# A change to a kernel

A Trainium2 kernel in raw Bass. Each change is traced through the code before it is run; then its result is given, and at the end why.

## The inputs

From the reference program:

~~~python
D_MODEL = 1024
BATCH = 1
SEQ = 512
DEPTH = 2
N_MIXERS = 2
N_NSA_LAYERS = (DEPTH + N_MIXERS - 1) // N_MIXERS
N_SSD_LAYERS = DEPTH // N_MIXERS
NSA_HEADS = 16
NSA_HEAD_DIM = 64
NSA_KV_GROUPS = 4
NSA_HEADS_PER_GROUP = NSA_HEADS // NSA_KV_GROUPS
COMP_BLOCK = 32
COMP_STRIDE = 16
COMP_HIDDEN = 256
SEL_BLOCK = 64
N_SELECT = 16
N_LOCAL_BLOCKS = 2
WINDOW = 512
N_BRANCHES = 3
WIN_Q_BLOCK = 128
SEL_Q_BLOCK = 16
NSA_Q_DIM = NSA_HEADS * NSA_HEAD_DIM
NSA_KV_DIM = NSA_KV_GROUPS * NSA_HEAD_DIM
NSA_PROJ_DIM = NSA_Q_DIM + 2 * N_BRANCHES * NSA_KV_DIM + NSA_HEADS * N_BRANCHES
SSD_EXPAND = 2
SSD_D_INNER = SSD_EXPAND * D_MODEL
SSD_HEAD_DIM = 64
SSD_HEADS = SSD_D_INNER // SSD_HEAD_DIM
SSD_GROUPS = 4
SSD_STATE = 128
SSD_CONV = 4
SSD_CHUNK = 128
SSD_CONV_DIM = SSD_D_INNER + 2 * SSD_GROUPS * SSD_STATE
SSD_PROJ_DIM = SSD_D_INNER + SSD_CONV_DIM + SSD_HEADS
FFN_HIDDEN = 2816
FFN_CONV = 3
RMS_EPS = 1e-6
NEG_INF = -1e30
SEL_FORCE = 1e9
DEPTH_2 = 1
CHUNK = 64
def setup_inputs(seed=0):
    out = dict(first_inputs(seed))
    for name, value in second_inputs(seed + 1).items():
        if name != "x":
            out[name + "_2"] = value
    return out
def setup_inputs(seed=0):
    import zlib
    import numpy as np
    out = dict(_drawn_inputs(seed))
    spreads = {}
    factors = {'ssd_conv_b': 3.601, 'ssd_d': 3.685, 'ada_b_2': 3.679, 'norm_gains_2': 8.0}
    for name, (base, spread) in spreads.items():
        noise = np.random.default_rng([zlib.crc32(name.encode()), seed]).standard_normal(out[name].shape)
        drawn = base * np.exp(spread * noise) if base else spread * noise
        out[name] = __import__('jax').numpy.asarray(drawn.astype(out[name].dtype))
    for name, factor in factors.items():
        out[name] = (out[name] * factor).astype(out[name].dtype)
    return out
~~~

## The kernel

This version passes the check below. Parts that the changes do not touch are left out, as marked.

~~~python
from contextlib import ExitStack
import numpy as np
import concourse.bass as bass
from concourse import mybir
F32 = mybir.dt.float32
F32R = mybir.dt.float32r
ALU = mybir.AluOpType
ACT = mybir.ActivationFunctionType
AX = mybir.AxisListType
P = 128
S = 512
NT = S // P
D = 1024
KD = D // P
# ... lines 15 to 17 left out
HD = 64
NQ = 8
NC = (S - 32) // 16 + 1
SH = 32
CH = 24
# ... lines 23 to 38 left out
RAWS = 3
# ... lines 40 to 47 left out
START, TILES, PARTS, FIRST = {}, {}, {}, {}
# ... lines 49 to 58 left out
    START[_name], TILES[_name], PARTS[_name], FIRST[_name] = len(PANELS), _n, _parts, _lead
# ... lines 60 to 108 left out
def made(g):
    return sum(1 for k in range(g + 1) if k not in PAIRED)
# ... lines 111 to 174 left out
COL = {}
_n = 0
for _name, _k in PARAMS:
    COL[_name] = _n
    _n += _k
NPAR = _n
# ... lines 181 to 216 left out
class Chain:
    def __init__(self, eng, sem):
        self.eng, self.sem, self.n, self.off = eng, sem, 0, 0
    def __call__(self, ins):
        ins.then_inc(self.sem, 1)
        self.n += 1
        return self.n + self.off
    def wait(self, value=None):
        self.eng.wait_ge(self.sem, self.n + self.off if value is None else value)
def build(nc, w8, w22, xT, params, heads, w_cmp, w_ada, out):
    with ExitStack() as ctx:
        def sem(name):
            return ctx.enter_context(nc.semaphore(name))
        base = [16512]
        def sb(name, shape, dt=F32, at=None):
            size = 4 * int(np.prod(shape[1:]))
            size = (size + 31) // 32 * 32
            if at is None:
                at = base[0]
                base[0] += size
            assert at + size <= 229344, (name, at + size)
            t = nc.alloc_sbuf_tensor_at(name, shape, dt, offset=at)
            where[name] = at
            return t
        where = {}
        h = sb("h", [P, KD, S])
        raw = [sb(f"raw{k}", [P, D]) for k in range(RAWS)]
# ... lines 244 to 249 left out
        ident = sb("ident", [P, P])
        ones = sb("ones", [P, P])
        par = sb("par", [P, NPAR])
# ... lines 253 to 258 left out
        def at(kb):
            return arena + int(kb * 1024)
# ... lines 261 to 294 left out
        vz = sb("vz", [P, NT, 4, HD], F32, where["sqr"])
        ptc = sb("ptc", [P, 2, 2, P], F32, where["ssum"])
        gt = sb("gt", [P, S], F32, where["tmp"])
        w_gate = sb("w_gate", [P, KD, 64], F32, at(120.25))
        sel2 = sb("sel2", [P, 48], F32, at(122.5))
        hg = sb("hg", [P, 2, 4, 32], F32, where["tmp"] + 2048)
# ... lines 301 to 303 left out
        cv = sb("cv", [P, CH, S], F32, at(32))
        zb = sb("zb", [P, NZ, S], F32, at(80))
        yhi = sb("yhi", [P, NZ, S], F32R, at(48))
        ylo = sb("ylo", [P, NZ, S], F32R, at(16))
        xdt = sb("xdt", [P, SH, HD], F32, at(0))
        xdec = sb("xdec", [P, SH, HD], F32, at(8))
        state = sb("state", [P, SH, HD], F32, at(16))
# ... lines 311 to 317 stand in the diff
                sb("xbuf2", [P, S], F32, at(124.25)), sb("xbuf3", [P, S], F32, at(127.25))]
        cum_t = sb("cum_t", [SH, NT, P], F32, at(127.25))
        exp_t = sb("exp_t", [SH, NT, P], F32, at(124.25))
        spad = sb("spad", [P, UP], F32, at(116))
# ... lines 322 to 327 left out
        acs = sb("acs", [P, 3, NT, SH], F32, at(122.25))
# ... lines 329 to 346 left out
        wsum = sb("wsum", [P, 4, S], F32, at(112))
        raw.append(sb("raw_more", [P, D], F32, at(120)))
        u2 = sb("u2", [P, 2, S // 2], F32, at(124))
        u3 = sb("u3", [P, S // 2], F32, at(126))
# ... lines 351 to 356 stand in the diff
        stat_ps, bc_ps = bank[5], bank[4]
        s_raw = [sem(f"raw_landed{k}") for k in range(RAWS + 1)]
        s_x = [sem(f"x_tile_landed{k}") for k in range(KD)]
        s_first = sem("first_half_panel_landed")
# ... lines 361 to 366 left out
        s_lo = sem("weight_lo_made")
# ... lines 368 to 435 left out
        s_xd = sem("x_dt_made")
# ... lines 437 to 439 left out
        s_dec = sem("decays_made")
        s_xdec = sem("x_decayed")
        s_cb = sem("cb_made")
        s_cbk = sem("cb_kept")
        s_rows = sem("cumsum_rows_kept")
        s_erows = sem("cumsum_row_exps")
        s_stored = sem("cumsum_rows_stored")
        s_row = [sem(f"cumsum_row_spread{k}") for k in range(4)]
        s_xrow = [sem(f"exp_row_spread{k}") for k in range(4)]
# ... lines 449 to 455 stand in the diff
        s_gq = sem("group_squares_made")
        s_gs = sem("group_sums_made")
        s_gn = sem("group_norm_steps")
        s_gr = sem("group_roots_made")
        s_gb = sem("group_rstd_spread")
        s_yk = sem("y_kept")
        s_st = sem("state_products")
# ... lines 463 to 477 left out
        def col(name, k=0, rows=P):
            c = COL[name] + k
            return par[0:rows, c:c + 1]
        block = ctx.enter_context(nc.Block())
        def segs(U):
            if U // 2 == 1:
                return xbuf[U][:, :]
# ... lines 485 to 490 stand in the diff
            return bank[4 + n % 2]
        def quarter(x, s):
            t, qt = step_of(s)
# ... lines 494 to 506 left out
        def gates_of(t):
            at_ = 24 * (t // 4) + 3 * (t % 4)
            return slice(at_, at_ + 13, 12)
# ... lines 510 to 537 left out
        def hid_hi_free(eng, k):
            if k < 4:
                eng.wait_ge(s_pe, made(PAIR0["UP3"] - 1))
# ... lines 541 to 550 left out
        def _(sp):
            sp.dma_start(par[:, 0:64], params[:, 0:64]).then_inc(s_gain, 16)
            def load(g):
                src, at_, off, nb = PANELS[g]
                k, held = RAW_OF[g], RAW_BEFORE[g]
                if held in PAIRED:
                    name, n, row = PAIRED[held]
                    sp.wait_ge(s_ulo, unit_made(name, n, "A22" if row else "A12"))
                    sp.wait_ge(s_wsum, sums_done(name, n, 3 if row else 4))
                elif held is not None:
                    sp.wait_ge(s_lo, made(held))
                if held is not None:
                    sp.wait_ge(s_raw[k], 16 * RAW_NTH[g])
                panel_of = (w8 if src == "w8" else w22)[at_][:, off * P:(off + nb) * P]
                sp.dma_start(raw[k][:, 0:nb * P], panel_of).then_inc(s_raw[k], 16)
            def load_ada(n):
                if n >= ADA_RING:
                    sp.wait_ge(s_ada_w[n % ADA_RING], 16 * (n // ADA_RING))
                    sp.wait_ge(s_ada_k, n - ADA_RING + 1)
                sp.dma_start(ada_w[:, n % ADA_RING, :], w_ada[n // KD, n % KD])\
                    .then_inc(s_ada_w[n % ADA_RING], 16)
            def load_tokens(j):
                sp.dma_start(h[:, j, :], xT[:, j, :]).then_inc(s_x[j], 16)
            def store_rows(rows, tile, made, n):
                sp.wait_ge(made, 1)
                sp.dma_start(rows.rearrange("c h t -> h c t"), tile[:, :, :]).then_inc(s_stored, 16)
                sp.wait_ge(s_stored, 16 * n)
            def row_of(rows, U):
                return rows[U // 8, 4 * (U % 8):4 * (U % 8) + 4, :].rearrange("h t -> (h t)")\
                    .unsqueeze(0).to_broadcast([P, S])
            def spread_row(U):
                if U >= 4:
                    sp.wait_ge(s_rl, U - 3)
                sp.dma_start(rowb[U % 4][:, :], row_of(cum_rows, U)).then_inc(s_row[U % 4], 16)
            def spread_exp_row(U):
                sp.wait_ge(s_y, U - 3)
                sp.dma_start(xbuf[U % 4][:, :], row_of(exp_rows, U)).then_inc(s_xrow[U % 4], 16)
            def scan_rows(first, last):
                for U in range(first, last):
                    if U < 8 * NT:
                        spread_row(U)
                    if U == 10:
                        sp.wait_ge(s_cv, 40)
                    if U >= 10:
                        spread_exp_row(U - 2)
            sp.dma_start(raw[0][:, 0:D // 2], w8[0][:, 0:D // 2]).then_inc(s_first, 16)
            load_tokens(1)
            sp.dma_start(raw[0][:, D // 2:D], w8[0][:, D // 2:D]).then_inc(s_raw[0], 16)
            for j in (3, 5, 7):
                load_tokens(j)
            for g, j in ((1, 3), (2, 5)):
                sp.wait_ge(s_x[j], 16)
                load(g)
            sp.wait_ge(s_x[KD - 1], 16)
            sp.dma_start(par[:, 64:NPAR], params[:, 64:NPAR]).then_inc(s_in, 16)
            sp.dma_start(pos_t[:, :], params[:, NPAR:NPAR + NPOS]).then_inc(s_in, 16)
            scan_at = START["SSD_OUT"]
            for g in range(RAWS, TOTAL):
                load(g)
                if g == START["SSD_IN"] + 8:
                    sp.wait_ge(s_pe, START["SSD_IN"])
                    sp.dma_start(hpar[:, 0:2, :].rearrange("p a h -> p (a h)"), heads.to_broadcast([P, 2 * SH]))\
                        .then_inc(s_heads, 16)
# ... lines 614 to 624 stand in the diff
                        sp.wait_ge(s_pe, START[name])
                        for n in (2 * k, 2 * k + 1):
                            load_ada(KD * ADA_HALF * half + n)
            at_ = RES["DOWN3"]
            for j in range(KD):
                sp.wait_ge(s_h, at_ + j + 1)
                sp.dma_start(out[:, j, cols_of(HEAD)], h[:, j, cols_of(HEAD)]).then_inc(s_out, 16)
            for j in range(KD):
                if j % 2:
                    sp.wait_ge(s_hd, j // 2 + 1)
                else:
                    sp.wait_ge(s_h, at_ + KD + j // 2 + 1)
                sp.dma_start(out[:, j, cols_of(TAIL)], h[:, j, cols_of(TAIL)]).then_inc(s_out, 16)
            sp.wait_ge(s_out, 16 * 16)
        @block.gpsimd
        def _(pool):
            chain = Chain(pool, s_pool)
            chain(pool.memset(small[:, 30:31], 0.0))
            chain(pool.memset(ident[:, :], 0.0))
# ... lines 644 to 648 left out
            chain(pool.memset(usum[:, :], 1.0))
            chain.wait()
            chain(pool.affine_select(out=usum[:, :], in_=usum[:, :], compare_op=ALU.is_ge, fill=0.0,
                                     base=0, pattern=[[1, P]], channel_multiplier=-1))
            chain(pool.affine_select(out=ident[:, :], in_=ident[:, :], compare_op=ALU.not_equal, fill=1.0,
# ... lines 654 to 660 left out
            chain.wait()
            pool.memset(eps, EPS).then_inc(s_const, 1)
            def add_update(name, half, js=range(KD)):
                for j in js:
                    pool.wait_ge(s_add, RES[name] + KD * half + j + 1)
                    hs = cols_of(half)
                    pool.tensor_tensor(h[:, j, hs], tmp[:, j % 2, hs], h[:, j, hs], ALU.add).then_inc(s_h, 1)
# ... lines 668 to 672 left out
            def weight_sums(name):
                for n in range(PAIRS[name]):
                    gate = PAIR0[name] + 2 * n
                    a1, a2 = raw[RAW_OF[gate]], raw[RAW_OF[gate + 1]]
# ... lines 677 to 681 left out
                    pool.tensor_tensor(s1, a2[:, 0:S], a2[:, S:2 * S], ALU.add).then_inc(s_wsum, 1)
# ... lines 683 to 689 left out
            def decay_state(G):
                c, hs = G // 4, slice(8 * (G % 4), 8 * (G % 4) + 8)
                pool.wait_ge(s_y, 2 * G + 2)
                pool.wait_ge(s_stk, G - 4 + 1)
                pool.tensor_tensor(state[:, hs, :], state[:, hs, :],
# ... lines 695 to 707 stand in the diff
                for U in (2 * G, 2 * G + 1) if c else ():
                    pool.wait_ge(s_xrow[U % 4], 16 * ((U - 8) // 4 + 1))
# ... lines 710 to 716 stand in the diff
            for name in ("SSD_OUT", "DOWN2", "CONV_OUT"):
                add_update(name, HEAD)
                add_update(name, TAIL)
            weight_sums("UP3")
# ... lines 721 to 723 left out
        def _(pe):
            def token_sums(to, src, half, first, last):
                for t in tiles_of(half):
                    mm = pe.matmul(to[:, t:t + 1], src[:, t * P:(t + 1) * P], ones[:, 0:1],
                                   start=first and t == tiles_of(half)[0], stop=last, skip_group_check=True)
# ... lines 729 to 746 left out
            def spread(q, half):
                pe.wait_ge(s_rt, NORM[q, half])
                for t in tiles_of(half):
                    mm = pe.matmul(bc_bank(q)[:, t * P:(t + 1) * P], rt[:, t:t + 1].to_broadcast([P, P]), ident[:, :],
# ... lines 751 to 772 left out
            def pair_product(name, n, what, role):
# ... lines 774 to 778 left out
                for kb in range(4):
# ... lines 780 to 787 left out
                    pe.matmul(to, whi[w][:, cols], x_hi, start=what in ("P1", "P5") and kb == 0, stop=False,
                              skip_group_check=True)
# ... lines 790 to 822 left out
            def project_in(name, q, freed, between=(), in_head=(), third=None):
                def tile_free(t):
                    pe.wait_ge(s_lo, made(panel(name, t)))
# ... lines 826 to 864 left out
            def project_out(name, hi, lo, q, freed, skip=0, only=None, ada=None, between=(), in_tail=()):
# ... lines 866 to 879 left out
                def whole_part(t, p):
                    k = panel(name, t, p) - START[name]
                    pe.wait_ge(s_lo, made(panel(name, t, p)))
# ... lines 883 to 889 left out
                def lead_block(t, p, kb):
                    if kb == 0:
                        pe.wait_ge(s_lo, made(panel(name, t, p)))
# ... lines 893 to 996 left out
            pe.wait_ge(s_lo, GATES + 1)
# ... lines 998 to 1086 left out
            def filler(i):
                for c, kb in FILLER.get(i, ()):
                    if kb == 0:
                        pe.wait_ge(s_lo, c + 1)
# ... lines 1091 to 1130 left out
            def cumulate_rows():
                pe.wait_ge(s_dtk, 1)
                for c in range(NT):
                    mm = pe.matmul(bank[5][0:SH, c * P:(c + 1) * P], dtk[:, c, 1, :], usum[:, :],
                                   start=True, stop=True)
                mm.then_inc(s_ac, 1)
            def cumulate():
                pe.wait_ge(s_rows, 1)
                for c in range(NT):
                    pe.transpose(bank[5][:, c * SH:(c + 1) * SH], cum_t[:, c, :], ident[0:SH, 0:SH])
# ... lines 1141 to 1145 left out
            def turn_b(c):
                if c:
                    pe.wait_ge(s_bt, c)
                for g in range(4):
                    mm = pe.transpose(bank[1][:, g * P:(g + 1) * P], cv[:, g, c * P:(c + 1) * P], ident[:, :])
                mm.then_inc(s_xtp, 1)
            def turn_x(G):
                c, g = G // 4, G % 4
                if G >= 2:
                    pe.wait_ge(s_xd, G - 1)
                for k in range(4):
                    mm = pe.transpose(turned_x(G)[:, k * P:(k + 1) * P],
                                      cv[:, 8 + 4 * g + k, c * P:(c + 1) * P], ident[:, :])
                mm.then_inc(s_xtp, 1)
            def products_cb(G):
                c, g = G // 4, G % 4
# ... lines 1162 to 1174 stand in the diff
                    if c:
                        pe.wait_ge(s_cx, U - 8 + 1)
                        pe.wait_ge(s_stk, 4 * (c - 1) + g + 1)
                    for k in range(4):
# ... lines 1179 to 1185 stand in the diff
                    mm.then_inc(s_y, 1)
# ... lines 1187 to 1194 stand in the diff
                pe.matmul(bank[7][:, :], btoks[c % 2][:, g, :],
                          xdec[:, 8 * g:8 * g + 8, :].rearrange("p h d -> p (h d)"),
                          start=True, stop=True).then_inc(s_st, 1)
            def group_sums(G):
# ... lines 1199 to 1204 left out
            def spread_group(g):
                for t in range(NT):
                    mm = pe.matmul(bank[g % 2][:, t * P:(t + 1) * P],
                                   gst[:, 2, 4 * g + t:4 * g + t + 1].to_broadcast([P, P]), ident[:, :],
# ... lines 1209 to 1242 left out
            pe.wait_ge(s_xd, 4 * NT)
# ... lines 1244 to 1277 left out
        def _(act):
            chain = Chain(act, s_act)
            def weight_hi(g):
# ... lines 1281 to 1283 left out
                if g in (GATE_PANEL, DT_PANEL):
                    act.activation(small[:, 14:15], par[:, 0:1], ACT.Copy).then_inc(s_hi, 1)
# ... lines 1286 to 1291 left out
                elif g >= SLOTS:
                    act.wait_ge(s_pe, made(g - SLOTS))
                act.activation(whi[g % SLOTS][:, 0:n], raw[RAW_OF[g]][:, 0:n], ACT.Copy).then_inc(s_hi, 1)
# ... lines 1295 to 1298 left out
            def stats_keep(q):
                act.wait_ge(s_bc, NORM[q, None])
                act.activation(rstd_b[:, :], bc_ps[:, :], ACT.Copy).then_inc(s_rb, 1)
# ... lines 1302 to 1305 left out
            def project_out(name, m, q):
                chain(act.activation(small[:, 12:13], par[:, 0:1], ACT.Square))
                chain.wait()
                chain(act.activation(small[:, 13:14], small[:, 12:13], ACT.Sqrt))
                for g in range(START[name], held_panel(name, TILES[name] - HELD)):
                    t, p = PLACE[g]
                    if p == last_part(name):
                        act.wait_ge(s_pe, made(g))
                        act.activation(m[:, t, :], bank[out_bank(name, t)][:, :], ACT.Copy).then_inc(s_m, 1)
# ... lines 1315 to 1327 left out
            def take_tail(name, m, k):
                t = TILES[name] - HELD + k
                act.wait_ge(s_pe, made(held_panel(name, t)))
# ... lines 1331 to 1357 left out
            def ffn_up(name, layer, hidden_before, q):
                st, ev = START[name], EV[name]
                def first_tap(c):
                    k = layer * 44 + c
                    act.wait_ge(s_ev, ev + c + 1)
                    act.activation(tmp[:, c % 2, :], upad[:, c % 2, 2:2 + S], ACT.Identity,
                                   scale=col("ffn_w", 3 * k + 2), bias=col("ffn_b", k)).then_inc(s_tap, 1)
                def post(c):
# ... lines 1366 to 1369 left out
                    else:
                        act.wait_ge(s_hid, hidden_before + t + 1)
                        act.activation(hid_hi[:, t, :], hid[:, :], ACT.Copy).then_inc(s_xh, 1)
# ... lines 1373 to 1395 left out
            for j in range(KD):
                act.wait_ge(s_x[j], 16)
                act.activation(xhi[:, j, :], h[:, j, :], ACT.Copy, scale=col("gains", j)).then_inc(s_xh, 1)
                if j == 1:
                    act.wait_ge(s_raw[0], 16)
                    act.activation(whi[0][:, half:D], raw[0][:, half:D], ACT.Copy).then_inc(s_hi, 1)
# ... lines 1402 to 1408 left out
            chain.wait()
            act.activation(csil[:, 0:1], csil[:, 0:1], ACT.Copy).then_inc(s_csil, 1)
# ... lines 1411 to 1418 left out
            for kv, dup in enumerate((dk, dv)):
                act.wait_ge(s_pos, 2 * kv + 2)
                act.wait_ge(s_ev, taken(2 * kv + 1))
                for half in range(2):
                    for a in range(2):
                        act.dma_start(dup[half * HD:(half + 1) * HD, a:a + 3:2, :],
                                      stg[a * HD:(a + 1) * HD, 2 * kv:2 * kv + 2, half, :]).then_inc(s_dup[kv], 16)
# ... lines 1426 to 1454 left out
            def compressed_exps(t):
                act.wait_ge(s_cd, t + 1)
                p = pcmp[:, t % 2, :, :, 0:NC].rearrange("p a q c -> p (a q) c")
                act.activation(p, p, ACT.Exp, scale=QSCALE).then_inc(s_ce, 1)
            def keep_turned(s):
# ... lines 1460 to 1468 left out
                if s % 4 == 0:
# ... lines 1470 to 1473 left out
                    act.activation(ptc[:, t % 2, :, :].rearrange("p a q -> p (a q)"), turn_bank(at_)[:, 0:2 * P],
                                   ACT.Copy).then_inc(s_tk, 1)
# ... lines 1476 to 1500 left out
            def ssd_tap(c):
# ... lines 1502 to 1504 left out
                act.activation(cacc[:, c % 2, :], spad[:, 3:3 + S], ACT.Identity,
                               scale=col("ssd_w", 4 * c + 3), bias=col("ssd_b", c)).then_inc(s_tap, 1)
# ... lines 1507 to 1514 left out
            def softplus(part):
                if part == 0:
# ... lines 1517 to 1519 left out
                    act.activation(dw[:, 1, :, :], dw[:, 1, :, :], ACT.Exp, scale=-1.0).then_inc(s_dta, 1)
# ... lines 1521 to 1524 left out
            def segment_exps(G):
# ... lines 1526 to 1528 left out
                elif G == 2:
                    act.wait_ge(s_pe, START["SSD_OUT"])
                for U in (2 * G, 2 * G + 1):
                    act.wait_ge(s_row[U % 4], 16 * (U // 4 + 1))
                    if G == 3:
                        act.wait_ge(s_y, U - 5)
                    elif G > 3:
                        act.wait_ge(s_y, U - 3)
                    for k in range(4):
                        hd = 4 * (U % 8) + k
                        ins = act.activation(segs(U)[:, k * P:(k + 1) * P], rowb[U % 4][:, k * P:(k + 1) * P],
                                             ACT.Relu, scale=-1.0, bias=acs[:, 0, c, hd:hd + 1])
                    ins.then_inc(s_rl, 1)
                for U in (2 * G, 2 * G + 1):
                    act.wait_ge(s_rl, U + 1)
                    act.activation(segs(U), segs(U), ACT.Exp, scale=-1.0).then_inc(s_ee, 1)
            def keep_b(c):
                act.wait_ge(s_xtp, 5 * c + 1)
                if c >= 2:
                    act.wait_ge(s_st, 4 * (c - 1))
                act.activation(btoks[c % 2][:, :, :].rearrange("p g n -> p (g n)"), bank[1][:, :], ACT.Copy)\
                    .then_inc(s_bt, 1)
            def first_exps():
# ... lines 1552 to 1555 left out
                act.activation(acs[:, 1:3, :, :], acs[:, 1:3, :, :], ACT.Exp).then_inc(s_dec, 1)
# ... lines 1557 to 1564 left out
            for c in range(1, 41):
# ... lines 1566 to 1572 left out
                elif c == DT_AT:
                    ssd_silu(c - 1)
                else:
                    ssd_silu(c)
# ... lines 1577 to 1590 stand in the diff
                if G:
                    act.wait_ge(s_gs, G)
                act.activation(tmp[:, 1, :].rearrange("p (r l) -> p r l", r=4),
                               zb[:, 4 * g:4 * g + 4, c * P:(c + 1) * P], ACT.Square).then_inc(s_gq, 1)
            def group_roots(g):
                act.wait_ge(s_gs, 4 * (NT - 1) + g + 1)
                act.activation(gst[:, 1, 4 * g:4 * g + 4], stat_ps[:, 4 * g:4 * g + 4], ACT.Sqrt,
                               scale=1.0 / (4 * P), bias=eps).then_inc(s_gr, 1)
            for G in range(4 * NT):
# ... lines 1600 to 1607 stand in the diff
                if g == 2 and c + 1 < NT - 1:
                    keep_b(c + 1)
                if G == 4 * NT - 1:
                    group_roots(1)
                if G >= 1:
                    group_square(G - 1)
            for j in range(NZ):
# ... lines 1615 to 1623 left out
                act.activation(yhi[:, j, :], zb[:, j, :], ACT.Copy).then_inc(s_xh, 1)
            project_out("SSD_OUT", m_x, Q_SSD_POST)
            plain_seam("SSD_OUT", m_x, Q_SSD_POST, lambda j: col("gains", 48 + j), 3 * (KD - 1))
# ... lines 1627 to 1662 left out
            for c in range(24):
                weight_hi(st + c + SLOTS)
                if c >= 16:
                    act.wait_ge(s_hid, MADE["CONV_IN"] + 2 * KD + c - 16 + 1)
                    act.activation(yc_hi[:, c - 16, :], cyt[:, c % 2, :], ACT.Copy).then_inc(s_xh, 1)
# ... lines 1668 to 1670 left out
            def unit_hi(name, n, unit):
# ... lines 1672 to 1684 left out
                else:
                    act.wait_ge(s_pe, made(PAIR0[name] - SLOTS + place))
                act.activation(whi[w][:, cols], src, ACT.Copy).then_inc(s_uhi, 1)
            def sums_hi(t):
                act.wait_ge(s_tsum, (1, 5, 9, 13)[t])
                act.activation(t_hi[:, t, :, :], t_f[:, t, :, :], ACT.Copy).then_inc(s_thi, 1)
            def hidden_hi(k):
                act.wait_ge(s_hid, base_t + k + 1)
                hid_hi_free(act, k)
                act.activation(hid_hi_last(k, slice(0, S)), hid_f[k][:, :].rearrange("p (a n) -> p a n", a=2),
                               ACT.Copy).then_inc(s_xh, 1)
# ... lines 1696 to 1707 left out
            def seed(n):
# ... lines 1709 to 1713 left out
                act.activation(half_of(pair_bank(n, "Y")), half_of(pair_bank(n, "X")), ACT.Copy).then_inc(s_seed, 1)
            def keep_u2(n):
# ... lines 1716 to 1718 left out
                act.activation(u2[:, n % 2, :], half_of(pair_bank(n, "Y")), ACT.Copy).then_inc(s_u2, 1)
            def keep_u3(n):
# ... lines 1721 to 1723 left out
                act.activation(u3[:, :], half_of(pair_bank(n, "Y")), ACT.Copy).then_inc(s_u3, 1)
            for c in range(CLASSIC["UP3"]):
                if c % 2 == 0:
                    act.wait_ge(s_pe, made(START["UP3"] + c))
# ... lines 1728 to 1776 left out
        def _(dve):
# ... lines 1778 to 1893 left out
            def add_square(m, t, half, last):
# ... lines 1895 to 1902 left out
                ins = dve.tensor_tensor(ssum[:, tok], ssum[:, tok], tmp[:, 0, tok], ALU.add)
# ... lines 1904 to 1923 left out
            def ffn_up(name, layer, xt_at, tile_at, q):
# ... lines 1925 to 1934 left out
                def convolve(c):
# ... lines 1936 to 1942 left out
                    ins = dve.scalar_tensor_tensor(out=tmp[:, v, :], in0=upad[:, v, 0:S],
# ... lines 1944 to 2021 left out
            for t in range(NT):
                ins = dve.tensor_scalar(vtok[:, t, :], bank[4 + t][:, :], rt[:, t:t + 1], None, ALU.mult)
            ins.then_inc(s_v, 1)
# ... lines 2025 to 2037 left out
            for qt in range(NT):
                rows = slice(32 * qt, 32 * qt + NC)
                ins = dve.tensor_copy(vz[rows, qt, :, :].rearrange("p g d -> p (g d)"), bank[5][rows, 0:4 * HD])
            ins.then_inc(s_kv, 1)
# ... lines 2042 to 2046 left out
            def masked(s):
# ... lines 2048 to 2050 left out
                for g in range(4):
                    dve.wait_ge(s_S, 4 * s + g + 1)
                    dve.tensor_tensor_reduce(pbuf[:, s % 3, g, 0:n], bank[g][:, 0:n], mbig[:, S - n:S], 1.0,
                                             -3e38, ALU.add, ALU.max, stat[:, b, g:g + 1]).then_inc(s_sc, 1)
                dve.wait_ge(s_sc, 4 * s + 4)
                dve.tensor_scalar(stat[:, b, 4:8], stat[:, b, 0:4], -QSCALE, None, ALU.mult).then_inc(s_nb, 1)
            def scaled(s):
# ... lines 2058 to 2061 left out
                chain.wait()
# ... lines 2063 to 2067 left out
                chain.wait()
# ... lines 2069 to 2071 left out
            def compressed_masked(t):
# ... lines 2073 to 2076 left out
                for a in range(2):
                    dve.tensor_tensor(
                        pcmp[:, b, a, :, 0:NC],
                        turn_bank(SCORE_AT[t] + a)[:, 0:P].rearrange("p (q c) -> p q c", c=32)[:, :, 0:NC],
                        mcmp[:, :, :], ALU.add).then_inc(s_csm, 1)
# ... lines 2082 to 2084 left out
                chain.wait()
                dve.tensor_tensor(p, p, cstat[:, b, 0:8].unsqueeze(2).to_broadcast([P, 8, NC]), ALU.subtract)\
                    .then_inc(s_cd, 1)
            def compressed_scaled(t):
# ... lines 2089 to 2092 left out
                chain.wait()
                chain(dve.reciprocal(cstat[:, b, 16:24], cstat[:, b, 8:16]))
                chain.wait()
# ... lines 2096 to 2098 left out
                chain.wait()
# ... lines 2100 to 2133 left out
            chain.wait()
# ... lines 2135 to 2141 left out
            chain.wait()
# ... lines 2143 to 2150 left out
            def ssd_convolve(c):
                dve.wait_ge(s_tap, 44 + c + 1)
                for tap in (2, 1, 0):
                    ins = dve.scalar_tensor_tensor(
                        out=cacc[:, c % 2, :], in0=spad[:, tap:tap + S], scalar=col("ssd_w", 4 * c + tap),
                        in1=cacc[:, c % 2, :], op0=ALU.mult, op1=ALU.add)
                    if tap:
                        chain(ins)
                        chain.wait()
                    else:
                        ins.then_inc(s_cacc, 1)
                dve.wait_ge(s_cacc, c + 1)
            def softplus(part):
                if part == 0:
                    dve.wait_ge(s_dtp, 1)
                    dve.tensor_tensor(dw[:, 0, :, :], bank[5][:, 0:NT * SH].rearrange("p (t h) -> p t h", t=NT),
                                      hpar[:, 0, :].unsqueeze(1).to_broadcast([P, NT, SH]), ALU.add).then_inc(s_dt, 1)
                elif part == 1:
                    dve.wait_ge(s_dta, 3)
                    dve.tensor_scalar(dw[:, 2, :, :], dw[:, 1, :, :], 1.0, None, ALU.add).then_inc(s_dt, 1)
                    dve.wait_ge(s_dt, 2)
                    chain(dve.tensor_scalar(dw[:, 4, :, :], dw[:, 2, :, :], 1.0, 1e-30, ALU.subtract, ALU.max))
                elif part == 2:
                    chain.wait()
                    chain(dve.reciprocal(dw[:, 4, :, :], dw[:, 4, :, :]))
                    chain.wait()
                    dve.tensor_tensor(dw[:, 4, :, :], dw[:, 4, :, :], dw[:, 1, :, :], ALU.mult).then_inc(s_dt, 1)
                else:
# ... lines 2179 to 2182 left out
                    chain.wait()
                    dve.tensor_tensor(dw[:, 2, :, :], dw[:, 2, :, :], dw[:, 1, :, :], ALU.mult).then_inc(s_dt, 1)
                    dve.wait_ge(s_dt, 4)
                    dve.tensor_tensor(dw[:, 3, :, :], dw[:, 3, :, :], dw[:, 2, :, :], ALU.add).then_inc(s_dt, 1)
                    dve.wait_ge(s_dt, 5)
                    dve.scalar_tensor_tensor(out=dtk[:, :, 0, :], in0=dw[:, 0, :, :], scalar=0.0, in1=dw[:, 3, :, :],
                                             op0=ALU.max, op1=ALU.add).then_inc(s_dt, 1)
                    dve.tensor_scalar(hpar[:, 3, :], hpar[:, 2, :], -1.0, None, ALU.mult).then_inc(s_dt, 1)
                    dve.wait_ge(s_dt, 7)
                    dve.tensor_tensor(dtk[:, :, 1, :], dtk[:, :, 0, :],
                                      hpar[:, 3, :].unsqueeze(1).to_broadcast([P, NT, SH]), ALU.mult).then_inc(s_dtk, 1)
            def x_dt(G):
                c, k = G // 4, G % 4
                dve.wait_ge(s_xtp, G + 1 + min(c + 1, NT - 1))
# ... lines 2197 to 2230 stand in the diff
                hs = slice(8 * g, 8 * g + 8)
                pr = bank[7][:, :].rearrange("p (h d) -> p h d", h=8)
                if c == 0:
                    dve.tensor_copy(state[:, hs, :], pr).then_inc(s_stk, 1)
                else:
                    dve.wait_ge(s_sm, G - 4 + 1)
                    dve.tensor_tensor(state[:, hs, :], state[:, hs, :], pr, ALU.add).then_inc(s_stk, 1)
# ... lines 2238 to 2241 left out
            for c in range(41):
# ... lines 2243 to 2246 left out
                if c == DT_AT + 14:
                    dve.wait_ge(s_ac, 2)
                    sums = bank[5][:, 0:2 * NT * SH].rearrange("p (a c h) -> p a c h", a=2, c=NT)
                    chain(dve.tensor_copy(acs[:, 0, :, :], sums[:, 0, :, :]))
                    chain(dve.tensor_copy(acs[:, 2, :, :], sums[:, 1, :, :]))
                    chain.wait()
                    dve.tensor_tensor(acs[:, 1, :, :], acs[:, 2, :, :], acs[:, 0, :, :], ALU.subtract)\
# ... lines 2254 to 2278 left out
            def inverse_roots(g):
                cols = slice(4 * g, 4 * g + 4)
                dve.wait_ge(s_gr, g + 1)
                dve.reciprocal(gst[:, 2, cols], gst[:, 1, cols]).then_inc(s_gn, 1)
            for G in range(4 * NT - 1):
# ... lines 2284 to 2291 left out
                    dve.wait_ge(s_cv, 40)
                if G == 4 * NT - 2:
                    inverse_roots(0)
                gated(G)
# ... lines 2296 to 2301 stand in the diff
                    .then_inc(s_xt, 1)
            inverse_roots(1)
            for j in range(NZ):
                g = j // 4
# ... lines 2306 to 2314 left out
                dve.scalar_tensor_tensor(out=zb[:, j, :], in0=zb[:, j, :], scalar=col("norm_w", j),
# ... lines 2316 to 2320 left out
            project_out("SSD_OUT", m_x, Q_SSD_POST)
            plain_seam("SSD_OUT", m_x, Q_SSD_POST, lambda j: col("gains", 40 + j), "UP2",
                       lambda j: col("gains", 48 + j), 3 * KD, 3 * (KD - 1))
            chain(dve.memset(upad[:, :, 0:2], 0.0))
            chain.wait()
# ... lines 2326 to 2379 left out
            chain.wait()
# ... lines 2381 to 2385 left out
            for c in range(24):
# ... lines 2387 to 2390 left out
                elif c < 16:
                    dve.wait_ge(s_ev, ev + 8)
                    chain.wait()
# ... lines 2394 to 2396 left out
                    for tap in (1, 0):
                        chain.wait()
# ... lines 2399 to 2401 left out
                else:
                    chain.wait()
# ... lines 2404 to 2406 left out
                    chain.wait()
# ... lines 2408 to 2418 left out
            def operand_sum(t):
# ... lines 2420 to 2425 left out
                if t == 2:
                    chain.wait()
                else:
                    dve.wait_ge(s_tsum, 1 if t == 1 else 5)
                for k in range(4):
# ... lines 2431 to 2433 left out
                    dve.scalar_tensor_tensor(out=t_f[:, t, k, :], in0=in0, scalar=bias, in1=in1,
                                             op0=ALU.add, op1=ALU.subtract).then_inc(s_tsum, 1)
# ... lines 2436 to 2451 left out
            def hidden_lo(k):
                dve.wait_ge(s_xh, XT["DOWN3"] + 1 + k)
                dve.tensor_tensor(hid_l[k][:, :].rearrange("p (a n) -> p a n", a=2),
                                  hid_f[k][:, :].rearrange("p (a n) -> p a n", a=2),
                                  hid_hi_last(k, slice(0, S)).bitcast(F32), ALU.subtract).then_inc(s_xt, 1)
            def gate_tail(n):
# ... lines 2458 to 2460 left out
                dve.tensor_tensor(c12[:, :], half_of(pair_bank(n, "Z")), u2[:, n % 2, :], ALU.add).then_inc(s_c12, 1)
            def corner_tail(n):
# ... lines 2463 to 2465 left out
                dve.tensor_tensor(rise[:, cols_of(TAIL)], half_of(pair_bank(n, "Z")), u3[:, :], ALU.add)                    .then_inc(s_c22, 1)
# ... lines 2467 to 2552 left out
def pack(inputs):
# ... lines 2554 to 2598 left out
    par = np.concatenate(
# ... lines 2600 to 2625 left out
~~~

## The check

Each version is built for the chip and then run in the instruction-level simulator with its race detector on. The run must end, and the outputs must be finite and agree with the reference within bounds. A version can fail by a data race, a semaphore race, a deadlock, NaN or inf, wrong values, a read of memory that it has not written, or a refusal by the build. The simulator fills memory that was never written with NaN and refuses most reads of bytes that still belong to an earlier tile.

## Change 1, to the kernel above

~~~diff
--- before.py
+++ after.py
@@ -311,7 +311,6 @@
         btoks = [sb("btok0", [P, 4, P], F32, where["tmp"]), sb("btok1", [P, 4, P], F32, at(24))]
         ebuf = sb("ebuf", [P, 2, S], F32, at(26))
         usum = sb("usum", [P, P], F32, at(129.25))
-        cbuf = [sb("cbuf0", [P, P], F32, at(129.75)), sb("cbuf1", [P, P], F32, at(31))]
         rowb = [sb("row0", [P, S], F32, at(112)), sb("row1", [P, S], F32, at(114)),
                 sb("row2", [P, S], F32, at(116)), sb("row3", [P, S], F32, where["ssum"])]
         xbuf = [sb("xbuf0", [P, S], F32, at(118.25)), sb("xbuf1", [P, S], F32, at(120.25)),
@@ -351,6 +350,8 @@
         c12 = sb("c12", [P, S // 2], F32, at(128))
         bdiff = sb("bdiff", [P, 4], F32, at(129.25))
         silu_, rise = tmp[:, 0, :], tmp[:, 1, :]
+        held_raw = [(START["SSD_OUT"] + k) % RAWS for k in (1, 2)]
+        diag = [sb(f"diag{k}", [P, KD, P], F32, where[f"raw{held_raw[k]}"]) for k in range(2)]
         cum_rows = nc.dram_tensor("cum_rows", (NT, SH, P), F32, kind="Internal").ap()
         exp_rows = nc.dram_tensor("exp_rows", (NT, SH, P), F32, kind="Internal").ap()
         bank = [ctx.enter_context(nc.psum_tensor(f"bank{k}", [P, 512], F32)) for k in range(8)]
@@ -449,7 +450,7 @@
         s_sm = sem("states_decayed")
         s_rl = sem("segments_clamped")
         s_ee = sem("segment_exps")
-        s_xda = sem("first_heads_decayed")
+        s_diag = sem("skip_diagonals_made")
         s_w = sem("ssd_weights_made")
         s_cx = sem("c_scaled")
         s_y = sem("y_made")
@@ -485,6 +486,8 @@
             return (ebuf if U // 2 % 2 == 0 and U >= 2 else sqr)[:, U % 2, :]
         def y_bank(G):
             return bank[3 - G % 2]
+        def masked_cb(G):
+            return bank[6][:, (1 + G % 2) * P:(2 + G % 2) * P]
         def turned_x(G):
             return bank[(4, 0)[G % 2]]
         def turn_bank(n):
@@ -614,11 +617,10 @@
                 if g == scan_at + 2:
                     store_rows(cum_rows, cum_t, s_rows, 1)
                     scan_rows(0, 4)
-                if g == scan_at + 4:
+                if g == scan_at + 3:
                     store_rows(exp_rows, exp_t, s_erows, 2)
-                    scan_rows(4, 8)
-                if g == scan_at + 5:
-                    scan_rows(8, 8 * NT + 2)
+                    scan_rows(4, 8 * NT + 2)
+                    sp.wait_ge(s_y, 8 * NT)
                 for half, name in enumerate(("DOWN1", "DOWN2")):
                     k = g - START[name] - 7
                     if 0 <= k < 16:
@@ -695,13 +697,16 @@
                                    acs[:, 2, c, hs].unsqueeze(2).to_broadcast([P, 8, HD]),
                                    ALU.mult).then_inc(s_sm, 1)
             def decay_x(G):
-                c, hs = G // 4, slice(8 * (G % 4) + (4 if G >= 4 else 0), 8 * (G % 4) + 8)
+                hs = slice(8 * G, 8 * G + 8)
                 pool.wait_ge(s_xd, G + 1)
-                if c:
-                    pool.wait_ge(s_st, G - 4 + 1)
                 pool.tensor_tensor(xdec[:, hs, :], xdt[:, hs, :],
-                                   acs[:, 1, c, hs].unsqueeze(2).to_broadcast([P, 4 if c else 8, HD]),
+                                   acs[:, 1, 0, hs].unsqueeze(2).to_broadcast([P, 8, HD]),
                                    ALU.mult).then_inc(s_xdec, 1)
+            for k in range(2):
+                pool.wait_ge(s_lo, made(START["SSD_OUT"] + 1 + k))
+                skips = par[:, COL["dskip"] + KD * k:COL["dskip"] + KD * (k + 1)]
+                pool.tensor_tensor(diag[k][:, :, :], ident[:, :].unsqueeze(1).to_broadcast([P, KD, P]),
+                                   skips.unsqueeze(2).to_broadcast([P, KD, P]), ALU.mult).then_inc(s_diag, 1)
             pool.wait_ge(s_dec, 1)
             for G in range(4 * NT):
                 c, g = G // 4, G % 4
@@ -710,7 +715,7 @@
                     b = xbuf[U % 4][:, :].rearrange("p (a l) -> p a l", a=4)
                     pool.tensor_tensor(b, b, cv[:, 4 + g, c * P:(c + 1) * P].unsqueeze(1).to_broadcast([P, 4, P]),
                                        ALU.mult).then_inc(s_cx, 1)
-                if G < 4 * (NT - 1):
+                if c == 0:
                     decay_x(G)
                 if 4 <= G - 1 < 4 * (NT - 1):
                     decay_state(G - 1)
@@ -1162,13 +1167,22 @@
                 tok = slice(c * P, (c + 1) * P)
                 if G:
                     pe.wait_ge(s_cbk, G)
+                    pe.wait_ge(s_w, 2 * G)
                 pe.matmul(bank[6][:, 0:P], cv[:, g, tok], cv[:, 4 + g, tok], start=True, stop=True)\
                     .then_inc(s_cb, 1)
             def outputs(G):
                 c, g = G // 4, G % 4
-                pe.wait_ge(s_xd, G + 1)
                 if G >= 2:
                     pe.wait_ge(s_yk, G - 1)
+                else:
+                    pe.wait_ge(s_xd, G + 1)
+                if c == 0:
+                    pe.wait_ge(s_diag, g // 2 + 1)
+                for r in range(4):
+                    pe.matmul(y_bank(G)[:, r * P:(r + 1) * P], diag[g // 2][:, 4 * (g % 2) + r, :],
+                              cv[:, 8 + 4 * g + r, c * P:(c + 1) * P], start=r == 0, stop=False,
+                              skip_group_check=True)
+                pe.wait_ge(s_xd, G + 1)
                 for v in range(2):
                     U = 2 * G + v
                     pe.wait_ge(s_w, U + 1)
@@ -1179,7 +1193,7 @@
                         hd = 8 * g + 4 * v + k
                         o = y_bank(G)[(hd % 2) * HD:(hd % 2 + 1) * HD, (hd // 2 % 4) * P:(hd // 2 % 4 + 1) * P]
                         mm = pe.matmul(o, xdt[:, hd, :], segs(U)[:, k * P:(k + 1) * P],
-                                       start=True, stop=c == 0, skip_group_check=True)
+                                       start=False, stop=c == 0, skip_group_check=True)
                         if c:
                             mm = pe.matmul(o, state[:, hd, :], xbuf[U % 4][:, k * P:(k + 1) * P],
                                            start=False, stop=True, skip_group_check=True)
@@ -1187,8 +1201,6 @@
             def states(G):
                 c, g = G // 4, G % 4
                 pe.wait_ge(s_xdec, G + 1)
-                if c:
-                    pe.wait_ge(s_xda, G - 4 + 1)
                 pe.wait_ge(s_bt, c + 1)
                 if G:
                     pe.wait_ge(s_stk, G)
@@ -1577,14 +1589,6 @@
                     softplus(c - DT_AT - 3)
                     if c == 38:
                         first_exps()
-            def decay_x(G):
-                c, g = G // 4, G % 4
-                act.wait_ge(s_dec, 1)
-                act.wait_ge(s_xd, G + 1)
-                act.wait_ge(s_st, G - 4 + 1)
-                for hd in range(8 * g, 8 * g + 4):
-                    ins = act.activation(xdec[:, hd, :], xdt[:, hd, :], ACT.Copy, scale=acs[:, 1, c, hd:hd + 1])
-                ins.then_inc(s_xda, 1)
             def group_square(G):
                 c, g = G // 4, G % 4
                 act.wait_ge(s_yk, G + 1)
@@ -1600,8 +1604,6 @@
                 c, g = G // 4, G % 4
                 if 3 <= G + 1 < 4 * NT:
                     segment_exps(G + 1)
-                if 4 <= G + 1 < 4 * (NT - 1):
-                    decay_x(G + 1)
                 if G == 4 * NT - 2:
                     act.activation(small[:, 13:14], small[:, 12:13], ACT.Sqrt)
                     group_roots(0)
@@ -2197,34 +2199,36 @@
                 if c:
                     dve.wait_ge(s_y, 2 * (G - 4) + 2)
                     dve.wait_ge(s_xdec, G - 4 + 1)
-                    if c > 1:
-                        dve.wait_ge(s_xda, G - 8 + 1)
                 dve.tensor_tensor(xdt[:, 8 * k:8 * k + 8, :], turned_x(G)[:, :].rearrange("p (h d) -> p h d", h=8),
                                   dtk[:, c, 0, 8 * k:8 * k + 8].unsqueeze(2).to_broadcast([P, 8, HD]),
                                   ALU.mult).then_inc(s_xd, 1)
             def causal_cb(G):
                 dve.wait_ge(s_cb, G + 1)
-                dve.tensor_tensor(cbuf[G % 2][:, :], bank[6][:, 0:P], usum[:, :], ALU.mult).then_inc(s_cbk, 1)
+                dve.tensor_tensor(masked_cb(G), bank[6][:, 0:P], usum[:, :], ALU.mult).then_inc(s_cbk, 1)
             def weights(G):
                 dve.wait_ge(s_cbk, G + 1)
                 for v in range(2):
                     U = 2 * G + v
                     dve.wait_ge(s_ee, U + 1)
                     b = segs(U).rearrange("p (a l) -> p a l", a=4)
-                    dve.tensor_tensor(b, b, cbuf[G % 2][:, :].unsqueeze(1).to_broadcast([P, 4, P]), ALU.mult)\
+                    dve.tensor_tensor(b, b, masked_cb(G).unsqueeze(1).to_broadcast([P, 4, P]), ALU.mult)\
                         .then_inc(s_w, 1)
             def gated(G):
                 c, g = G // 4, G % 4
                 tok = slice(c * P, (c + 1) * P)
                 dve.wait_ge(s_y, 2 * G + 2)
-                for r in range(4):
-                    x_ = cv[:, 8 + 4 * g + r, tok]
-                    chain(dve.scalar_tensor_tensor(
-                        out=x_, in0=x_, scalar=col("dskip", 4 * g + r), in1=y_bank(G)[:, r * P:(r + 1) * P],
-                        op0=ALU.mult, op1=ALU.add))
-                chain.wait()
                 dve.tensor_tensor(zb[:, 4 * g:4 * g + 4, tok], zb[:, 4 * g:4 * g + 4, tok],
-                                  cv[:, 8 + 4 * g:12 + 4 * g, tok], ALU.mult).then_inc(s_yk, 1)
+                                  y_bank(G)[:, :].rearrange("p (r l) -> p r l", r=4), ALU.mult).then_inc(s_yk, 1)
+            def decay_x(G):
+                c, hs = G // 4, slice(8 * (G % 4), 8 * (G % 4) + 8)
+                if G == 4:
+                    dve.wait_ge(s_dec, 1)
+                    dve.wait_ge(s_xdec, 4)
+                dve.wait_ge(s_xd, G + 1)
+                dve.wait_ge(s_st, G - 4 + 1)
+                dve.tensor_tensor(xdec[:, hs, :], xdt[:, hs, :],
+                                  acs[:, 1, c, hs].unsqueeze(2).to_broadcast([P, 8, HD]),
+                                  ALU.mult).then_inc(s_xdec, 1)
             def keep_state(G):
                 c, g = G // 4, G % 4
                 dve.wait_ge(s_st, G + 1)
@@ -2296,6 +2300,8 @@
                 if G + 2 < 4 * NT:
                     x_dt(G + 2)
                     causal_cb(G + 2)
+                    if 4 <= G + 2 < 4 * (NT - 1):
+                        decay_x(G + 2)
             def y_lo(j):
                 dve.wait_ge(s_xh, XT["SSD_OUT"] + j + 1)
                 dve.tensor_tensor(ylo[:, j, :], zb[:, j, :], yhi[:, j, :].bitcast(F32), ALU.subtract)\
~~~

### Trace

1. Hunks in order.
- `cbuf` removed.
- `diag[0..1]` added, [P, 8, P] fp32, at the addresses of two `raw` slots.
- `s_xda` becomes `s_diag`.
- `masked_cb(G)` is bank[6], columns 128:256 (even G) or 256:384 (odd G).
- SP: `scan_rows(4, 34)` moves to `scan_at + 3`, followed by a wait `s_y >= 32`.
- Pool: `decay_x` for c == 0 only; `diag` built after `s_lo` waits.
- PE: `products_cb` gains a wait `s_w >= 2G`; `outputs` gains four diagonal matmuls, head matmuls get `start=False`; `states` loses its `s_xda` wait.
- ACT `decay_x` and its call removed.
- DVE: `x_dt` loses its `s_xda` wait; `causal_cb` and `weights` use `masked_cb`; `gated` multiplies `zb` by `y_bank`; `decay_x` added for G = 4..11.

2. Space and legality. `diag` is 4·8·128 = 4096 bytes, equal to a `raw` slot (4·1024), so nothing grows. `causal_cb` has one PSUM tensor input, one SBUF input and an fp32 PSUM output. `weights` and `gated` have one PSUM input each. The Trainium skill, PSUM — Partial Sum Buffer, allows VectorE one PSUM tensor input and 4-byte writes. The Pool product has SBUF operands only, so every new operand is legal.

3. Who touches the `raw` slots under `diag`? Let a = `scan_at`. Pool waits `s_lo >= made(a+1+k)`, the count after which `load` itself reuses a slot; RAW_OF is left out, but `raw[g % 3]` fits `(START + k) % RAWS`. The landing of panel a+1+k precedes its lo copy. The next panels for those slots are a+4 and a+5. SP loads a+3 into the third slot, runs the scan rows, waits `s_y >= 32`, then loads a+4. `s_y` reaches 32 on the last matmul of `outputs(15)`; the Trainium skill, TensorE: Matmul & The Clock Gate, states that matmuls complete in program order. The diagonal reads are therefore done before the reload. On the PE side `s_diag >= g // 2 + 1` at G = 0..3 gives 1, 1, 2, 2; later chunks inherit it.

4. Can SP's new order form a cycle? `load(a+3)` needs `s_lo >= made(a)`, as before. `spread_row(4)` waits `s_rl >= 1`; `spread_exp_row(8)` waits `s_y >= 5`; the last, U = 31, waits 28. `outputs(0)` now needs `s_diag`, hence `s_lo >= made(a+1)`, and `outputs(2)` needs `made(a+2)`. The passing SP issued `load(a+4)` and `load(a+5)` before `scan_rows(4, 8)` and `scan_rows(8, 34)`, and these loads wait on exactly those two counts. Group 2 needed rows 4 and 5, which lay behind `load(a+4)`, so `made(a+1)` was reached before `outputs(2)`; likewise `made(a+2)` before group 4. Whether both are reached before `outputs(0)` on ACT and DVE lies in lines left out. Nothing printed in the scan loops consumes panel a+4 or later.

5. Bank 6, PE against DVE. `products_cb(G)` writes 0:128. Before it: `s_cbk >= G` covers `causal_cb(G-1)`, and `s_w >= 2G` covers both reads in `weights(G-1)`. G = 1 waits 1 and 2; G = 8 waits 8 and 16; G = 15 waits 15 and 30. After it: `causal_cb(G)` waits `s_cb >= G+1`, and `weights(G)` waits `s_cbk >= G+1`. The next PE write waits `s_w >= 2G+2`. The chain is strict, and no PE write overlaps a DVE access.

6. Does that chain close on itself? It needs `weights(G-1)` ahead of `causal_cb(G)` on DVE, since the latter blocks on `s_cb >= G+1`. The loop prints `gated(G)`, then `x_dt(G+2)`, `causal_cb(G+2)`; the call of `weights` and the prologue for G = 0, 1 are left out, as is the PE call order. If `weights(G+1)` stands above `gated(G)`, the order holds; `s_ee` for group G+1 needs `s_y >= 2G-1` or `2G`, from `outputs(G-1)`, which `gated(G-1)` has already awaited. The printed lines show no cycle.

7. Rewrite of the masked slot. `causal_cb(G+2)` overwrites what `weights(G)` read. It waits `s_cb >= G+3`, whose matmul waited `s_w >= 2G+4`, which is past `weights(G)`. `start=True` clears bits, not data, so columns 128:384 keep their values.

8. Accumulation in `y_bank(G)`. Matmul r = 0 has `start=True` over 128 partitions, clearing the whole bank's bits and writing 0:128. Matmuls r = 1..3 find clear bits and overwrite their columns. Head hd writes partitions (hd % 2)·64 onward and column block hd // 2 % 4, where bits are set, so it adds; the state matmul adds too. `diag[k][p, j, q]` is ident[p, q]·dskip[p, 8k+j]. For group g the index is 8·(g // 2) + 4·(g % 2) + r = 4g + r: g = 3, r = 3 gives 15. This matches the old `col("dskip", 4 * g + r)`, so the bank holds D·x + y, the old factor of `zb`.

9. What must the diagonal matmuls follow? Bank reuse: `s_yk >= G-1` is `gated(G-2)`, the last reader. For G = 0, 1 the old first wait `s_xd >= G+1` stays ahead of the first write. The `cv` chunks read are those that `turn_x(G)` transposed earlier on PE: for G < 2 through `s_xd`; for G ≥ 2, chunks of a new g (G = 2, 3) depend on `turn_x(G)` standing earlier in PE order, which is left out; `x_dt(G)` is issued two trips ahead and needs that transpose. `gated` no longer writes `cv`, which removes a writer.

10. `s_xdec` now has two producers. Pool gives 1..4, DVE gives 5..12. DVE's first increment follows its own wait `s_xdec >= 4`, so the order is fixed. `states(G)` waits G+1: G = 4 needs 5, G = 11 needs 12. `x_dt(G)` waits G-3: G = 8 needs 5, its own `decay_x(4)` read of `xdt`; G = 15 needs 12. Both totals are reached.

11. DVE `decay_x(G)`. It waits `s_xd >= G+1` for its own write, `s_st >= G-3` for the PE read of `xdec` by `states(G-4)`, and `s_dec` for `acs`. It is issued in trip G-2 after `gated(G-2)`; `states(G-4)` needs `s_stk >= G-4`, from `keep_state(G-5)`, whose call is left out but lies three groups behind. The waits removed with ACT's `decay_x` were `s_dec`, `s_xd`, `s_st`. Besides the `ACT.Exp` that itself raises `s_dec`, ACT's remaining reads of `acs` are plane 0, not the planes behind `s_dec`; `keep_b` keeps its `s_st` wait.

12. Weighing. No printed line yields a fault. The remaining risks are, in order, a cycle through `s_w >= 2G` or `s_diag` in unprinted call orders, then a conflict on the `raw` bytes. The riskiest new access is the reload of the slots under `diag`, closed by `sp.wait_ge(s_y, 8 * NT)`; bank 6 is closed by `pe.wait_ge(s_w, 2 * G)`. The version is expected to pass.

Verdict before the run: it passes the check (chance of passing: 66 in 100).

### Result

The version passed the check. It also gave the right result on a Trainium2 chip.

## Why change 1 passed

A near version failed with a data race:

~~~text
PsumBankConflict: PSUM bank conflict (core 0): PE WRITE(bank6) and the earlier DVE READ(bank6) both use PSUM bank 6, partitions 0-31, and nothing orders them: the earlier instruction is DVE instruction #1271 and engine PE is only synchronized with DVE instructions through #1269.
Prior Instruction I-20461 : DVE TensorTensor wait:S[segment_exps]>=2 out=[dt.float32@sqr_63_set+512:[[1024, 128], [1, 512]]] in=[dt.float32@sqr_63_set+512:[[1024, 128], [1, 512]], dt.float32@bank6_set+128:[[512, 128], [0, 4], [1, 128]]] op=AluOpType.mult  update:S[ssd_weights_made]++1
[cut]
~~~

From that version to this one:

~~~diff
--- before.py
+++ after.py
@@ -1168,4 +1168,5 @@
                 if G:
                     pe.wait_ge(s_cbk, G)
+                    pe.wait_ge(s_w, 2 * G)
                 pe.matmul(bank[6][:, 0:P], cv[:, g, tok], cv[:, 4 + g, tok], start=True, stop=True)\
                     .then_inc(s_cb, 1)
~~~

The change moves the masked product into PSUM bank 6: `masked_cb(G)` is columns 128:256 or 256:384, beside the columns 0:128 that `products_cb` writes. `weights(G)` now reads that bank twice on VectorE. The deciding rule comes from the Trainium skill, PSUM — Partial Sum Buffer: two engines on one bank and quadrant collide even at disjoint columns, so the guard goes by bank, not by address. The message applies the same rule.

`pe.wait_ge(s_cbk, G)` covers DVE's work only through `causal_cb(G-1)`. The added `pe.wait_ge(s_w, 2 * G)` covers both reads of `weights(G-1)`, since `s_w` gains two per group.

The near version lacks that wait. Its prior instruction I-20461 waits `segment_exps >= 2`, reads `bank6_set+128` and increments `ssd_weights_made`: this is `weights(0)` at U = 1, reading `masked_cb(0)`. The PE write is cut from the message; the only printed PE write to bank 6 is the matmul of `products_cb`, and at G = 1 the added wait `s_w >= 2` is the count that this read completes. PE was synchronized only through DVE #1269, and the read is #1271. Before the change no such wait was needed, because `weights` read `cbuf` in SBUF.

The second risk, a reload of the `raw` slots under `diag`, is closed by `sp.wait_ge(s_y, 8 * NT)`, 32 increments.

The trace in hindsight. The forecast was right. Step 5 decided it: bank 6 was ordered as a whole, with `s_w >= 2G` recounted as 2, 16 and 30 for G = 1, 8, 15. Steps 3, 4, 6, 9 and 11 rested on left-out lines: `RAW_OF`, when `made(a+1)` and `made(a+2)` are reached, and the call orders of `weights`, `turn_x` and `keep_state`. The run ended without deadlock or race, which settles the cycle doubts of steps 4, 6 and 11, the slot mapping of step 3 and the `cv` order of step 9. The agreeing values confirm the accumulation of step 8, also on the chip.

To carry over. When a change moves an intermediate from SBUF into spare columns of a PSUM bank that a matmul writes, list every VectorE or ScalarE access to that bank and check that the next matmul waits on the last of them. Disjoint columns in the same bank and quadrant give no protection.
